# A change to a kernel

A Trainium2 kernel in Tile for eight cores. Each change is traced through the code before it is run; then its result is given, and at the end why.

## The inputs

From the reference program:

~~~python
D_MODEL = 1024
BATCH = 1
SEQ = 1024
DEPTH = 1
PLE_DIM = 256
N_DIFF_HEADS = 8
DIFF_HEAD_DIM = 64
DIFF_V_DIM = 2 * DIFF_HEAD_DIM
N_RET_HEADS = 4
RET_KEY_DIM = 128
RET_VAL_DIM = 2 * RET_KEY_DIM
D_FF = 4 * D_MODEL
Q_BLOCK = 128
RET_CHUNK = 128
EPS = 1e-6
DIFF_QK_W = N_DIFF_HEADS * 2 * DIFF_HEAD_DIM
DIFF_V_W = N_DIFF_HEADS * DIFF_V_DIM
RET_QK_W = N_RET_HEADS * RET_KEY_DIM
RET_V_W = N_RET_HEADS * RET_VAL_DIM
IN_SPLITS = (DIFF_QK_W, DIFF_QK_W, DIFF_V_W,
             RET_QK_W, RET_QK_W, RET_V_W, RET_V_W,
             D_MODEL, D_MODEL)
D_IN = sum(IN_SPLITS)
kernel_name = "hybrid_diffattn_retention_gated_block"
_drawn_inputs = setup_float32
def setup_float32(seed: int = 0) -> dict:
    key = jax.random.key(0)
    ks = jax.random.split(key, 24)
    f32 = jnp.float32
    nrm = lambda k, shape, s: (jax.random.normal(k, shape, f32) * s)
    gain = lambda k, shape: 1.0 + 0.02 * jax.random.normal(k, shape, f32)
    L = DEPTH
    return {
        "x": nrm(ks[0], (BATCH, SEQ, D_MODEL), 1.0),
        "p": nrm(ks[1], (DEPTH, BATCH, SEQ, PLE_DIM), 1.0),
        "g_mix": gain(ks[2], (L, D_MODEL)),
        "w_in": nrm(ks[3], (L, D_MODEL, D_IN), D_MODEL ** -0.5),
        "lam_q1": nrm(ks[4], (L, DIFF_HEAD_DIM), 0.1),
        "lam_k1": nrm(ks[5], (L, DIFF_HEAD_DIM), 0.1),
        "lam_q2": nrm(ks[6], (L, DIFF_HEAD_DIM), 0.1),
        "lam_k2": nrm(ks[7], (L, DIFF_HEAD_DIM), 0.1),
        "g_diff_sub": gain(ks[8], (L, DIFF_V_DIM)),
        "g_ret_sub": gain(ks[9], (L, N_RET_HEADS, RET_VAL_DIM)),
        "w_branch_diff": nrm(ks[10], (L, DIFF_V_W, D_MODEL), DIFF_V_W ** -0.5),
        "w_branch_ret": nrm(ks[11], (L, RET_V_W, D_MODEL), RET_V_W ** -0.5),
        "w_out": nrm(ks[12], (L, D_MODEL, D_MODEL), D_MODEL ** -0.5),
        "g_mlp": gain(ks[13], (L, D_MODEL)),
        "w_ff1": nrm(ks[14], (L, D_MODEL, D_FF), D_MODEL ** -0.5),
        "w_ff2": nrm(ks[15], (L, D_FF, D_MODEL), D_FF ** -0.5),
        "g_ple": gain(ks[16], (L, D_MODEL)),
        "w_ple_gate": nrm(ks[17], (L, D_MODEL, D_MODEL), D_MODEL ** -0.5),
        "w_ple": nrm(ks[18], (L, PLE_DIM, D_MODEL), PLE_DIM ** -0.5),
        "g_final": gain(ks[19], (D_MODEL,)),
    }
def setup_float32(seed=0):
    import zlib
    import numpy as np
    out = dict(_drawn_inputs(seed))
    spreads = {}
    factors = {'g_mix': 2.93,
     'lam_k1': 4.391,
     'lam_q2': 4.605,
     'g_diff_sub': 178.721,
     'g_ret_sub': 75.953,
     'g_mlp': 10.022,
     'g_ple': 200.0,
     'g_final': 22.994,
     'p': 8.0,
     'w_ple_gate': 8.0,
     'w_ple': 8.0}
    for name, (base, spread) in spreads.items():
        noise = np.random.default_rng([zlib.crc32(name.encode()), seed]).standard_normal(out[name].shape)
        drawn = base * np.exp(spread * noise) if base else spread * noise
        out[name] = __import__('jax').numpy.asarray(drawn.astype(out[name].dtype))
    for name, factor in factors.items():
        out[name] = (out[name] * factor).astype(out[name].dtype)
    return out
def setup_inputs():
    return {k: jnp.asarray(v).astype(jnp.bfloat16) for k, v in setup_float32(0).items()}
~~~

## The kernel

This version passes the check below.

~~~python
import numpy as np
import concourse.bass as bass
import concourse.tile as tile
from concourse import mybir
F32 = mybir.dt.float32
F16 = mybir.dt.float16
BF16 = mybir.dt.bfloat16
ACT = mybir.ActivationFunctionType
ALU = mybir.AluOpType
GROUPS = [list(range(8))]
EPS = 1e-6
P = 128
NT = 8
def input_shard_spec():
    return {}
def _tables():
    f = np.float64
    ident = np.eye(P, dtype=np.float16)
    q = np.arange(P)[:, None].astype(f)
    u = np.arange(1024)[None, :].astype(f)
    bias = np.zeros((8, P, 1024), np.float16)
    for h in range(8):
        slope = 2.0 ** (-(h + 1))
        dist = q + 896 - u
        bias[h] = np.where(dist >= 0, -slope * dist, -60000.0).astype(np.float16)
    m = np.arange(P).astype(f)
    dm = np.zeros((8, P, P), np.float16)
    cst = np.zeros((8, P, 4), np.float32)
    for c in range(8):
        g = np.log(1.0 - 2.0 ** (-5.0 - (c // 2)))
        dm[c] = np.where(m[None, :] >= m[:, None], np.exp(-g * (m[:, None] + 1)), 0.0)
        cst[c, :, 0] = np.exp(g * (P - 1 - m))
        cst[c, :, 1] = np.exp(g * (m + 1))
        cst[c, :, 2] = np.exp(g * P)
    return ident, bias, dm, cst
def kernel(tc, ins, outs):
    nc = tc.nc
    out = outs[0]
    ident_np, bias_np, dm_np, cst_np = _tables()
    ident_d = nc.inline_tensor(ident_np, name="ident_tab")
    bias_d = nc.inline_tensor(bias_np, name="bias_tab")
    dm_d = nc.inline_tensor(dm_np, name="dm_tab")
    cst_d = nc.inline_tensor(cst_np, name="cst_tab")
    pid = nc.sync.partition_id()
    w_in = ins["w_in"]
    from contextlib import ExitStack
    with ExitStack() as st:
        const = st.enter_context(tc.sbuf_pool(name="const", bufs=1))
        ring = st.enter_context(tc.sbuf_pool(name="ring", bufs=7))
        work = st.enter_context(tc.sbuf_pool(name="work", bufs=2))
        attn_stack = ExitStack()
        small = st.enter_context(tc.sbuf_pool(name="small", bufs=4))
        attn = attn_stack.enter_context(tc.sbuf_pool(name="attn", bufs=1))
        big = st.enter_context(tc.psum_pool(name="big", bufs=2))
        mm = st.enter_context(tc.psum_pool(name="mm", bufs=4))
        def wtile(dt=BF16):
            return ring.tile([P, NT, 1024], dt, name="w", tag="w")
        def load_w(src, cols=None):
            t = wtile()
            nc.sync.dma_start(out=t[:], in_=src.rearrange("(k p) c -> p k c", p=P))
            return t
        ident = const.tile([P, P], F16, name="ident")
        nc.sync.dma_start(out=ident[:], in_=ident_d[:, :])
        gmix = attn.tile([P, 1024], BF16, name="gmix")
        nc.sync.dma_start(out=gmix[:], in_=ins["g_mix"][0, :].partition_broadcast(P))
        xs = []
        for t in range(NT):
            xt = work.tile([P, 1024], BF16, name="xt", tag="xt", bufs=2)
            nc.sync.dma_start(out=xt[:], in_=ins["x"][0, t * P:(t + 1) * P, :])
            xs.append(xt)
        def w_sec(dst, off):
            nc.sync.dma_start(
                out=dst, in_=w_in[0, :, bass.ds(off, P)].rearrange("(k p) c -> p k c", p=P)
            )
        wa = wtile()
        head = pid // 2
        odd = pid % 2
        w_sec(wa[:, :, 0:128], pid * 128)
        w_sec(wa[:, :, 128:256], pid * 128 + 1024)
        w_sec(wa[:, :, 256:384], head * 128 + 3072)
        w_sec(wa[:, :, 384:512], head * 128 + 3584)
        w_sec(wa[:, :, 512:640], pid * 128 + 2048)
        w_sec(wa[:, :, 640:768], pid * 128 + 4096)
        w_sec(wa[:, :, 768:896], head * 256 + odd * (-128) + 4224)
        w_sec(wa[:, :, 896:1024], pid * 128 + 5120)
        biasT = attn.tile([P, 1024], F16, name="biasT")
        nc.sync.dma_start(out=biasT[:], in_=bias_d[bass.ds(pid, 1), :, :].rearrange("o p f -> p (o f)"))
        dmT = attn.tile([P, P], F16, name="dmT")
        nc.sync.dma_start(out=dmT[:], in_=dm_d[bass.ds(pid, 1), :, :].rearrange("o p f -> p (o f)"))
        cst = const.tile([P, 4], F32, name="cst")
        nc.sync.dma_start(out=cst[:], in_=cst_d[bass.ds(pid, 1), :, :].rearrange("o p f -> p (o f)"))
        kdec, qdec, cdec = cst[:, 0:1], cst[:, 1:2], cst[:, 2:3]
        lamt = const.tile([P, 4, 64], BF16, name="lamt")
        for j, n in enumerate(("lam_q1", "lam_k1", "lam_q2", "lam_k2")):
            nc.sync.dma_start(out=lamt[:, j, :], in_=ins[n][0, :].partition_broadcast(P))
        gcol = const.tile([P, 2], BF16, name="gcol")
        nc.sync.dma_start(out=gcol[:, 0:1], in_=ins["g_diff_sub"][0, :].rearrange("(p o) -> p o", o=1))
        nc.sync.dma_start(
            out=gcol[:, 1:2],
            in_=ins["g_ret_sub"].rearrange("l h v -> (l h v)")[bass.ds(pid * 128, 128)].rearrange("(p o) -> p o", o=1),
        )
        xown = const.tile([P, 1024], BF16, name="xown")
        nc.sync.dma_start(out=xown[:], in_=ins["x"][0, bass.ds(pid * 128, 128), :])
        pown = const.tile([P, 256], BF16, name="pown")
        nc.sync.dma_start(out=pown[:], in_=ins["p"][0, 0, bass.ds(pid * 128, 128), :])
        wga = load_w(w_in[0, :, 6144:7168])
        wgr = load_w(w_in[0, :, 7168:8192])
        wbr = load_w(ins["w_branch_ret"][0, :, :])
        wbd = load_w(ins["w_branch_diff"][0, :, :])
        wpl = const.tile([P, 2, 1024], BF16, name="wpl")
        nc.sync.dma_start(out=wpl[:], in_=ins["w_ple"][0, :, :].rearrange("(k p) c -> p k c", p=P))
        gbc = {}
        for n in ("g_mlp", "g_ple"):
            gbc[n] = const.tile([P, 1024], BF16, name=n)
            nc.sync.dma_start(out=gbc[n][:], in_=ins[n][0, :].partition_broadcast(P))
        gbc["g_final"] = const.tile([P, 1024], BF16, name="g_final")
        nc.sync.dma_start(out=gbc["g_final"][:], in_=ins["g_final"][:].partition_broadcast(P))
        mhalf = const.tile([P, 1], F32, name="mhalf")
        nc.vector.memset(mhalf[:], -0.5)
        gc32 = const.tile([P, 2], F32, name="gc32")
        nc.vector.tensor_scalar(gc32[:, 0:1], gcol[:, 0:1], 0.8, None, ALU.mult)
        nc.vector.tensor_copy(gc32[:, 1:2], gcol[:, 1:2])
        lprod = const.tile([P, 2, 64], F32, name="lprod")
        lsum = const.tile([P, 2], F32, name="lsum")
        for j in range(2):
            nc.vector.tensor_tensor(lprod[:, j, :], lamt[:, 2 * j, :], lamt[:, 2 * j + 1, :], ALU.mult)
        nc.vector.reduce_sum(lsum[:], lprod[:], axis=mybir.AxisListType.X)
        lexp = const.tile([P, 2], F32, name="lexp")
        nc.scalar.activation(lexp[:], lsum[:], ACT.Exp)
        neglam = const.tile([P, 1], F32, name="neglam")
        nc.vector.scalar_tensor_tensor(neglam[:], lexp[:, 1:2], -0.2, lexp[:, 0:1], ALU.add, ALU.subtract)
        def rstd_of(ss, n, name):
            r = small.tile([P, 1], F32, name=name)
            nc.vector.tensor_scalar(r[:], ss, 1.0 / n, EPS, ALU.mult, ALU.add)
            nc.gpsimd.tensor_tensor(r[:], r[:], mhalf[:], ALU.pow)
            return r
        hT = wtile(F16)
        def transpose8(dst, src):
            pt = mm.tile([P, NT, P], F16, name="pt", tag="mm")
            for k in range(NT):
                nc.tensor.transpose(pt[:, k, :], src[:, k * P:(k + 1) * P], ident[:])
            nc.scalar.copy(dst[:, 0:4], pt[:, 0:4])
            nc.vector.tensor_copy(dst[:, 4:8], pt[:, 4:8])
        for t in range(NT):
            sq = work.tile([P, 1024], BF16, name="sq", tag="sq", bufs=1)
            ss = small.tile([P, 1], F32, name="ss")
            nc.scalar.activation(sq[:], xs[t][:], ACT.Square, accum_out=ss[:])
            r = rstd_of(ss[:], 1024, "r")
            h = work.tile([P, 1024], F16, name="h", tag="h")
            nc.vector.scalar_tensor_tensor(h[:], xs[t][:], r[:], gmix[:], ALU.mult, ALU.mult)
            transpose8(hT[:, :, t * P:(t + 1) * P], h)
        pidv = nc.vector.partition_id()
        hown = const.tile([P, NT, P], F16, name="hown")
        nc.vector.tensor_copy(hown[:], hT[:, :, bass.ds(pidv * 128, 128)])
        qz = attn.tile([P, 2, 1024], F16, name="qz")
        nc.gpsimd.memset(qz[64:128, 0, :], 0.0)
        nc.gpsimd.memset(qz[0:64, 1, :], 0.0)
        kT = attn.tile([P, 1024], F16, name="kT")
        qrT = attn.tile([P, 1024], F16, name="qrT")
        krT = attn.tile([P, 1024], F16, name="krT")
        vv = attn.tile([P, NT, P], F16, name="vv")
        vr = attn.tile([P, NT, 256], F16, name="vr")
        sil = attn.tile([P, NT, P], F16, name="sil")
        def projT(j, c):
            ps = mm.tile([P, 512], F32, name="ps", tag="mm")
            for k in range(NT):
                nc.tensor.matmul(ps[:], wa[:, k, j * P:(j + 1) * P], hT[:, k, c * 512:(c + 1) * 512],
                                 start=(k == 0), stop=(k == NT - 1))
            return ps
        for c in range(2):
            cs = slice(c * 512, (c + 1) * 512)
            ps = projT(2, c)
            nc.scalar.copy(qrT[:, cs], ps[:])
            ps = projT(3, c)
            nc.scalar.activation(krT[:, cs], ps[:], ACT.Copy, scale=float(128 ** -0.5))
            for t in range(c * 4, c * 4 + 4):
                ps = mm.tile([P, 512], F32, name="ps", tag="mm")
                for k in range(NT):
                    nc.tensor.matmul(ps[:], hT[:, k, t * P:(t + 1) * P], wa[:, k, 512:1024],
                                     start=(k == 0), stop=(k == NT - 1))
                nc.scalar.copy(vv[:, t, :], ps[:, 0:128])
                nc.vector.tensor_copy(vr[:, t, :], ps[:, 128:384])
                th = attn.tile([P, P], F32, name="th", tag="th", bufs=2)
                nc.scalar.activation(th[:], ps[:, 384:512], ACT.Tanh, scale=0.5)
                nc.vector.tensor_scalar(th[:], th[:], 0.5, 0.5, ALU.mult, ALU.add)
                nc.vector.tensor_tensor(sil[:, t, :], ps[:, 384:512], th[:], ALU.mult)
            ps = projT(0, c)
            nc.scalar.activation(qz[0:64, 0, cs], ps[0:64, :], ACT.Copy, scale=0.125)
            nc.vector.tensor_scalar(qz[64:128, 1, cs], ps[64:128, :], 0.125, None, ALU.mult)
            ps = projT(1, c)
            nc.vector.tensor_copy(kT[:, cs], ps[:])
        yrT = attn.tile([P, NT, P], F16, name="yrT")
        yrA = const.tile([P, NT, P], F16, name="yrA")
        R = attn.tile([P, 256], F32, name="R")
        for i in range(NT):
            cs = slice(i * P, (i + 1) * P)
            ps = mm.tile([P, P], F32, name="ps", tag="mm")
            nc.tensor.matmul(ps[:], krT[:, cs], qrT[:, cs], start=True, stop=True)
            s16 = attn.tile([P, P], F16, name="s16", tag="s16", bufs=2)
            nc.vector.tensor_tensor(s16[:], ps[:], dmT[:], ALU.mult)
            po = mm.tile([P, 256], F32, name="po", tag="mm")
            nc.tensor.matmul(po[:], s16[:], vr[:, i, :], start=True, stop=(i == 0))
            if i > 0:
                nc.tensor.matmul(po[:], qrT[:, cs], R16[:], start=False, stop=True)
            if i < NT - 1:
                pk = mm.tile([P, P], F16, name="pk", tag="mm")
                nc.tensor.transpose(pk[:], krT[:, cs], ident[:])
                kd = attn.tile([P, P], F16, name="kd", tag="kd", bufs=2)
                nc.scalar.activation(kd[:], pk[:], ACT.Copy, scale=kdec)
                pr = mm.tile([P, 256], F32, name="pr", tag="mm")
                nc.tensor.matmul(pr[:], kd[:], vr[:, i, :], start=True, stop=True)
                if i == 0:
                    nc.vector.tensor_copy(R[:], pr[:])
                else:
                    nc.vector.scalar_tensor_tensor(R[:], R[:], cdec, pr[:], ALU.mult, ALU.add)
                R16 = attn.tile([P, 256], F16, name="R16", tag="R16", bufs=2)
                nc.gpsimd.tensor_copy(R16[:], R[:])
            sq2 = attn.tile([P, 256], F32, name="sq2", tag="sq2", bufs=2)
            ss = small.tile([P, 1], F32, name="ss")
            nc.scalar.activation(sq2[:], po[:], ACT.Square, scale=qdec, accum_out=ss[:])
            r = rstd_of(ss[:], 256, "r")
            nc.vector.tensor_tensor(r[:], r[:], qdec, ALU.mult)
            y16 = attn.tile([P, P], F16, name="y16", tag="y16", bufs=2)
            nc.vector.scalar_tensor_tensor(y16[:], po[:, 0:128], r[:], sil[:, i, :], ALU.mult, ALU.mult)
            pt = mm.tile([P, P], F16, name="pt2", tag="mm")
            nc.tensor.transpose(pt[:], y16[:], ident[:])
            nc.scalar.activation(yrT[:, i, :], pt[:], ACT.Copy, scale=gc32[:, 1:2])
        def a2a(dst, src):
            with tc.collective(replica_groups=GROUPS, shared_outs=[dst[:]], sems=1) as cc:
                (recv,) = cc.sems
                inc = cc.remote_dma_broadcast_einops(dst[:], src[:], remote_sem=recv, rearrange="R p S f -> S p R f")
                cc.wait_inc(recv, inc, acquire=[dst[:]])
        a2a(yrA, yrT)
        yaT = attn.tile([P, NT, P], F16, name="yaT")
        yaA = const.tile([P, NT, P], F16, name="yaA")
        for i in range(NT):
            n = (i + 1) * P
            l2 = small.tile([P, 2], F32, name="l2")
            pexp = []
            for c in range(2):
                sc = big.tile([P, 1024], F32, name="sc", tag="big")
                for n0 in range(0, n, 512):
                    n1 = min(n, n0 + 512)
                    nc.tensor.matmul(sc[:, n0:n1], qz[:, c, i * P:(i + 1) * P], kT[:, n0:n1], start=True, stop=True)
                mx = small.tile([P, 1], F32, name="mx")
                nc.vector.tensor_tensor_reduce(
                    out=sc[:, :n], in0=sc[:, :n], in1=biasT[:, 1024 - n:], scale=-1.0, scalar=3.0e38,
                    op0=ALU.add, op1=ALU.min, accum_out=mx[:])
                pe = attn.tile([P, 1024], F16, name="pe", tag="pe", bufs=4)
                nc.scalar.activation(pe[:, :n], sc[:, :n], ACT.Exp, scale=-1.0, bias=mx[:], accum_out=l2[:, c:c + 1])
                pexp.append(pe)
            rec = small.tile([P, 2], F32, name="rec")
            nc.vector.reciprocal(rec[:], l2[:])
            dg = attn.tile([P, 2, P], F16, name="dg", tag="dg", bufs=2)
            nc.vector.tensor_scalar(dg[:, 0, :], ident[:], rec[:, 0:1], None, ALU.mult)
            nc.vector.tensor_scalar(dg[:, 1, :], ident[:], rec[:, 1:2], neglam[:], ALU.mult, ALU.mult)
            aT = attn.tile([P, NT, P], F16, name="aT", tag="aT", bufs=2)
            for g in range(0, i + 1, 4):
                g1 = min(i + 1, g + 4)
                pa = mm.tile([P, 4, P], F32, name="pa", tag="mm")
                for k in range(g, g1):
                    for c in range(2):
                        nc.tensor.matmul(pa[:, k - g, :], pexp[c][:, k * P:(k + 1) * P], dg[:, c, :],
                                         start=(c == 0), stop=(c == 1))
                nc.any.tensor_copy(aT[:, g:g1, :], pa[:, 0:g1 - g, :])
            po = mm.tile([P, P], F32, name="po", tag="mm")
            for k in range(i + 1):
                nc.tensor.matmul(po[:], aT[:, k, :], vv[:, k, :], start=(k == 0), stop=(k == i))
            sq2 = attn.tile([P, 256], F32, name="sq2", tag="sq2", bufs=2)
            ss = small.tile([P, 1], F32, name="ss")
            nc.scalar.activation(sq2[:, 0:128], po[:], ACT.Square, accum_out=ss[:])
            r = rstd_of(ss[:], 128, "r")
            y16 = attn.tile([P, P], F16, name="y16", tag="y16", bufs=2)
            nc.vector.tensor_scalar(y16[:], po[:], r[:], None, ALU.mult)
            pt = mm.tile([P, P], F16, name="pt2", tag="mm")
            nc.tensor.transpose(pt[:], y16[:], ident[:])
            nc.scalar.activation(yaT[:, i, :], pt[:], ACT.Copy, scale=gc32[:, 0:1])
        a2a(yaA, yaT)
        attn_stack.close()
        late = st.enter_context(tc.sbuf_pool(name="late", bufs=1, reuse_waits="tile"))
        def rowmm(lhs, w, half, nk=NT):
            ps = mm.tile([P, 512], F32, name="ps", tag="mm")
            for k in range(nk):
                nc.tensor.matmul(ps[:], lhs[:, k, :], w[:, k, half * 512:(half + 1) * 512],
                                 start=(k == 0), stop=(k == nk - 1))
            return ps
        sg = const.tile([P, 2, 1024], F16, name="sg")
        for j, w in enumerate((wga, wgr)):
            for hf in range(2):
                ps = rowmm(hown, w, hf)
                d = sg[:, j, hf * 512:(hf + 1) * 512]
                nc.scalar.activation(d, ps[:], ACT.Tanh, scale=0.5)
                nc.vector.tensor_scalar(d, d, 0.5, 0.5, ALU.mult, ALU.add)
        pp = const.tile([P, 1024], F32, name="pp")
        p16 = const.tile([P, 256], F16, name="p16")
        nc.vector.tensor_copy(p16[:], pown[:])
        ppt = mm.tile([P, 2, P], F16, name="ppt", tag="mm")
        for k in range(2):
            nc.tensor.transpose(ppt[:, k, :], p16[:, k * P:(k + 1) * P], ident[:])
        pT = const.tile([P, 2, P], F16, name="pT")
        nc.vector.tensor_copy(pT[:], ppt[:])
        for hf in range(2):
            ps = rowmm(pT, wpl, hf, nk=2)
            nc.scalar.copy(pp[:, hf * 512:(hf + 1) * 512], ps[:])
        wo = load_w(ins["w_out"][0, :, :])
        wf1 = [load_w(ins["w_ff1"][0, :, j * 1024:(j + 1) * 1024]) for j in range(4)]
        wf2 = [load_w(ins["w_ff2"][0, j * 1024:(j + 1) * 1024, :]) for j in range(4)]
        wpg = load_w(ins["w_ple_gate"][0, :, :])
        mixed = late.tile([P, 1024], F32, name="mixed")
        for hf in range(2):
            s = slice(hf * 512, (hf + 1) * 512)
            ps = rowmm(yrA, wbr, hf)
            nc.vector.tensor_tensor(mixed[:, s], ps[:], sg[:, 1, s], ALU.mult)
        m16 = late.tile([P, 1024], F16, name="m16")
        for hf in range(2):
            s = slice(hf * 512, (hf + 1) * 512)
            ps = rowmm(yaA, wbd, hf)
            tmp = late.tile([P, 512], F32, name="tmp", tag="tmp", bufs=2)
            nc.vector.tensor_tensor(tmp[:], ps[:], sg[:, 0, s], ALU.mult)
            nc.vector.tensor_tensor(m16[:, s], tmp[:], mixed[:, s], ALU.add)
        rowT = late.tile([P, NT, P], F16, name="rowT")
        transpose8(rowT, m16)
        x1 = late.tile([P, 1024], F32, name="x1")
        for hf in range(2):
            s = slice(hf * 512, (hf + 1) * 512)
            ps = rowmm(rowT, wo, hf)
            nc.vector.tensor_tensor(x1[:, s], ps[:], xown[:, s], ALU.add)
        def norm_rows(dst, src, g):
            sq = work.tile([P, 1024], BF16, name="sq", tag="sq", bufs=1)
            ss = small.tile([P, 1], F32, name="ss")
            nc.scalar.activation(sq[:], src[:], ACT.Square, accum_out=ss[:])
            r = rstd_of(ss[:], 1024, "r")
            nc.vector.scalar_tensor_tensor(dst[:], src[:], r[:], gbc[g][:], ALU.mult, ALU.mult)
        h2 = work.tile([P, 1024], F16, name="h", tag="h")
        norm_rows(h2, x1, "g_mlp")
        h2T = late.tile([P, NT, P], F16, name="h2T")
        transpose8(h2T, h2)
        fT = late.tile([P, 32, P], F16, name="fT")
        for b in range(8):
            ps = mm.tile([P, 4, P], F32, name="ps", tag="mm")
            for j in range(4):
                f = b * 4 + j
                for k in range(NT):
                    nc.tensor.matmul(ps[:, j, :], wf1[f // 8][:, k, (f % 8) * P:(f % 8 + 1) * P], h2T[:, k, :],
                                     start=(k == 0), stop=(k == NT - 1))
            rl = late.tile([P, 4, P], F32, name="rl", tag="rl", bufs=2)
            nc.scalar.activation(rl[:], ps[:], ACT.Relu)
            nc.vector.tensor_tensor(fT[:, b * 4:b * 4 + 4, :], rl[:], rl[:], ALU.mult)
        x2 = late.tile([P, 1024], F32, name="x2")
        px = big.tile([P, 2, 512], F32, name="px", tag="big")
        for f in range(32):
            for hf in range(2):
                nc.tensor.matmul(px[:, hf, :], fT[:, f, :], wf2[f // 8][:, f % 8, hf * 512:(hf + 1) * 512],
                                 start=(f == 0), stop=(f == 31))
        for hf in range(2):
            s = slice(hf * 512, (hf + 1) * 512)
            nc.vector.tensor_tensor(x2[:, s], px[:, hf, :], x1[:, s], ALU.add)
        h3 = work.tile([P, 1024], F16, name="h", tag="h")
        norm_rows(h3, x2, "g_ple")
        h3T = late.tile([P, NT, P], F16, name="h3T")
        transpose8(h3T, h3)
        x3 = late.tile([P, 1024], F32, name="x3")
        for hf in range(2):
            s = slice(hf * 512, (hf + 1) * 512)
            ps = rowmm(h3T, wpg, hf)
            gt = late.tile([P, 512], F32, name="tmp", tag="tmp", bufs=2)
            nc.scalar.activation(gt[:], ps[:], ACT.Tanh, scale=0.5)
            nc.vector.tensor_scalar(gt[:], gt[:], 0.5, 0.5, ALU.mult, ALU.add)
            nc.vector.tensor_tensor(gt[:], gt[:], pp[:, s], ALU.mult)
            nc.vector.tensor_tensor(x3[:, s], gt[:], x2[:, s], ALU.add)
        yo = late.tile([P, 1024], BF16, name="yo")
        norm_rows(yo, x3, "g_final")
        every = ring.tile([P, NT, 1024], BF16, name="every", tag="w")
        with tc.collective(replica_groups=GROUPS, shared_outs=[every[:]], sems=1) as cc:
            (recv,) = cc.sems
            inc = cc.remote_dma_broadcast_einops(every[:], yo[:], remote_sem=recv, repeat="R p f -> S p R f")
            cc.wait_inc(recv, inc, acquire=[every[:]])
        nc.sync.dma_start(out=out[0].rearrange("(r p) f -> p r f", p=P), in_=every[:])
~~~

## The check

Each version is built for the chip and then run in the instruction-level simulator with its race detector on. The run must end, and the outputs must be finite and agree with the reference within bounds. A version can fail by a data race, a semaphore race, a deadlock, NaN or inf, wrong values, a read of memory that it has not written, or a refusal by the build. The simulator fills memory that was never written with NaN and refuses most reads of bytes that still belong to an earlier tile. Tile gives a tile its slot at its first write; tiles of one tag take their slots in the order in which the code first writes them, while other ready work may be reordered; a deadlock over slots is found when the kernel is built. The race detector takes semaphore waits and drains, with what follows from them, as order. Queue order serves between TensorE's matmuls and transposes, except in the row-tile case below; on another engine it does not order a compute instruction's write after an earlier compute instruction's read, whatever the distance. It also counts as data races, when nothing orders them, two engines on one PSUM bank and 32-partition quadrant, reads included; two matmuls from different row tiles of one tiling mode into one bank and quadrant; and two Pool instructions in which different Q7 cores both read or both write the same 16 partitions, the cores being counted from each operand's start partition. A wait on an engine's compute instruction covers its earlier compute instructions. Most reads of SBUF or PSUM bytes last written under another tensor's name are refused, padding included.

## Change 1, to the kernel above

~~~diff
--- before.py
+++ after.py
@@ -1,4 +1,5 @@
 import numpy as np
+from contextlib import ExitStack
 import concourse.bass as bass
 import concourse.tile as tile
 from concourse import mybir
@@ -43,152 +44,232 @@
     cst_d = nc.inline_tensor(cst_np, name="cst_tab")
     pid = nc.sync.partition_id()
     w_in = ins["w_in"]
-    from contextlib import ExitStack
     with ExitStack() as st:
         const = st.enter_context(tc.sbuf_pool(name="const", bufs=1))
-        ring = st.enter_context(tc.sbuf_pool(name="ring", bufs=7))
+        ring = st.enter_context(tc.sbuf_pool(name="ring", bufs=15))
         work = st.enter_context(tc.sbuf_pool(name="work", bufs=2))
+        small = st.enter_context(tc.sbuf_pool(name="small", bufs=4))
         attn_stack = ExitStack()
-        small = st.enter_context(tc.sbuf_pool(name="small", bufs=4))
         attn = attn_stack.enter_context(tc.sbuf_pool(name="attn", bufs=1))
         big = st.enter_context(tc.psum_pool(name="big", bufs=2))
-        mm = st.enter_context(tc.psum_pool(name="mm", bufs=4))
-        def wtile(dt=BF16):
-            return ring.tile([P, NT, 1024], dt, name="w", tag="w")
-        def load_w(src, cols=None):
-            t = wtile()
-            nc.sync.dma_start(out=t[:], in_=src.rearrange("(k p) c -> p k c", p=P))
-            return t
-        ident = const.tile([P, P], F16, name="ident")
-        nc.sync.dma_start(out=ident[:], in_=ident_d[:, :])
-        gmix = attn.tile([P, 1024], BF16, name="gmix")
-        nc.sync.dma_start(out=gmix[:], in_=ins["g_mix"][0, :].partition_broadcast(P))
-        xs = []
-        for t in range(NT):
-            xt = work.tile([P, 1024], BF16, name="xt", tag="xt", bufs=2)
-            nc.sync.dma_start(out=xt[:], in_=ins["x"][0, t * P:(t + 1) * P, :])
-            xs.append(xt)
+        mm = st.enter_context(tc.psum_pool(name="mm", bufs=2))
+        at = st.enter_context(tc.psum_pool(name="at", bufs=2))
+        def slot(shape, dt=BF16):
+            return ring.tile(shape, dt, name="w", tag="w")
+        def load_cols(src):
+            r = []
+            for j in range(src.shape[1] // 512):
+                t = slot([P, NT, 512])
+                nc.sync.dma_start(out=t[:], in_=src[:, j * 512:(j + 1) * 512].rearrange("(k p) c -> p k c", p=P))
+                r.append(t)
+            return r
+        def load_rows(src):
+            r = []
+            for j in range(src.shape[0] // 512):
+                t = slot([P, 4, 1024])
+                nc.sync.dma_start(out=t[:], in_=src[j * 512:(j + 1) * 512, :].rearrange("(k p) c -> p k c", p=P))
+                r.append(t)
+            return r
         def w_sec(dst, off):
             nc.sync.dma_start(
                 out=dst, in_=w_in[0, :, bass.ds(off, P)].rearrange("(k p) c -> p k c", p=P)
             )
-        wa = wtile()
         head = pid // 2
         odd = pid % 2
-        w_sec(wa[:, :, 0:128], pid * 128)
-        w_sec(wa[:, :, 128:256], pid * 128 + 1024)
-        w_sec(wa[:, :, 256:384], head * 128 + 3072)
-        w_sec(wa[:, :, 384:512], head * 128 + 3584)
-        w_sec(wa[:, :, 512:640], pid * 128 + 2048)
-        w_sec(wa[:, :, 640:768], pid * 128 + 4096)
-        w_sec(wa[:, :, 768:896], head * 256 + odd * (-128) + 4224)
-        w_sec(wa[:, :, 896:1024], pid * 128 + 5120)
+        ident = const.tile([P, P], F16, name="ident")
+        gmix = attn.tile([P, 1024], BF16, name="gmix")
+        xs = [slot([P, 4, 1024]) for _ in range(2)]
+        def load_x(t):
+            nc.sync.dma_start(out=xs[t // 4][:, t % 4, :], in_=ins["x"][0, t * P:(t + 1) * P, :])
+        load_x(0)
+        nc.sync.dma_start(out=ident[:], in_=ident_d[:, :])
+        nc.sync.dma_start(out=gmix[:], in_=ins["g_mix"][0, :].partition_broadcast(P))
+        for t in range(1, 4):
+            load_x(t)
+        wq = slot([P, NT, 384])
+        w_sec(wq[:, :, 0:128], pid * 128)
+        w_sec(wq[:, :, 128:256], pid * 128 + 1024)
+        for t in range(4, 8):
+            load_x(t)
+        w_sec(wq[:, :, 256:384], pid * 128 + 2048)
         biasT = attn.tile([P, 1024], F16, name="biasT")
         nc.sync.dma_start(out=biasT[:], in_=bias_d[bass.ds(pid, 1), :, :].rearrange("o p f -> p (o f)"))
+        lamt = const.tile([P, 4, 64], BF16, name="lamt")
+        for j, n in enumerate(("lam_q1", "lam_k1", "lam_q2", "lam_k2")):
+            nc.sync.dma_start(out=lamt[:, j, :], in_=ins[n][0, :].partition_broadcast(P))
+        wr = slot([P, NT, 256])
+        w_sec(wr[:, :, 0:128], head * 128 + 3072)
+        w_sec(wr[:, :, 128:256], head * 128 + 3584)
+        wv = slot([P, NT, 384])
+        w_sec(wv[:, :, 0:128], pid * 128 + 4096)
+        w_sec(wv[:, :, 128:256], head * 256 + odd * (-128) + 4224)
+        w_sec(wv[:, :, 256:384], pid * 128 + 5120)
         dmT = attn.tile([P, P], F16, name="dmT")
         nc.sync.dma_start(out=dmT[:], in_=dm_d[bass.ds(pid, 1), :, :].rearrange("o p f -> p (o f)"))
         cst = const.tile([P, 4], F32, name="cst")
         nc.sync.dma_start(out=cst[:], in_=cst_d[bass.ds(pid, 1), :, :].rearrange("o p f -> p (o f)"))
         kdec, qdec, cdec = cst[:, 0:1], cst[:, 1:2], cst[:, 2:3]
-        lamt = const.tile([P, 4, 64], BF16, name="lamt")
-        for j, n in enumerate(("lam_q1", "lam_k1", "lam_q2", "lam_k2")):
-            nc.sync.dma_start(out=lamt[:, j, :], in_=ins[n][0, :].partition_broadcast(P))
         gcol = const.tile([P, 2], BF16, name="gcol")
         nc.sync.dma_start(out=gcol[:, 0:1], in_=ins["g_diff_sub"][0, :].rearrange("(p o) -> p o", o=1))
         nc.sync.dma_start(
             out=gcol[:, 1:2],
             in_=ins["g_ret_sub"].rearrange("l h v -> (l h v)")[bass.ds(pid * 128, 128)].rearrange("(p o) -> p o", o=1),
         )
+        hT = [slot([P, NT, 512], F16) for _ in range(2)]
         xown = const.tile([P, 1024], BF16, name="xown")
         nc.sync.dma_start(out=xown[:], in_=ins["x"][0, bass.ds(pid * 128, 128), :])
         pown = const.tile([P, 256], BF16, name="pown")
         nc.sync.dma_start(out=pown[:], in_=ins["p"][0, 0, bass.ds(pid * 128, 128), :])
-        wga = load_w(w_in[0, :, 6144:7168])
-        wgr = load_w(w_in[0, :, 7168:8192])
-        wbr = load_w(ins["w_branch_ret"][0, :, :])
-        wbd = load_w(ins["w_branch_diff"][0, :, :])
+        wga = load_cols(w_in[0, :, 6144:7168])
+        wgr = load_cols(w_in[0, :, 7168:8192])
         wpl = const.tile([P, 2, 1024], BF16, name="wpl")
         nc.sync.dma_start(out=wpl[:], in_=ins["w_ple"][0, :, :].rearrange("(k p) c -> p k c", p=P))
+        wbr = load_cols(ins["w_branch_ret"][0, :, :])
+        wbd = load_cols(ins["w_branch_diff"][0, :, :])
         gbc = {}
-        for n in ("g_mlp", "g_ple"):
+        for n in ("g_mlp", "g_ple", "g_final"):
             gbc[n] = const.tile([P, 1024], BF16, name=n)
-            nc.sync.dma_start(out=gbc[n][:], in_=ins[n][0, :].partition_broadcast(P))
-        gbc["g_final"] = const.tile([P, 1024], BF16, name="g_final")
-        nc.sync.dma_start(out=gbc["g_final"][:], in_=ins["g_final"][:].partition_broadcast(P))
+            src = ins[n][:] if n == "g_final" else ins[n][0, :]
+            nc.sync.dma_start(out=gbc[n][:], in_=src.partition_broadcast(P))
+        wo = load_cols(ins["w_out"][0, :, :])
+        wf1 = load_cols(ins["w_ff1"][0, :, :])
+        wf2 = load_rows(ins["w_ff2"][0, :, :])
+        wpg = load_cols(ins["w_ple_gate"][0, :, :])
         mhalf = const.tile([P, 1], F32, name="mhalf")
         nc.vector.memset(mhalf[:], -0.5)
         gc32 = const.tile([P, 2], F32, name="gc32")
-        nc.vector.tensor_scalar(gc32[:, 0:1], gcol[:, 0:1], 0.8, None, ALU.mult)
-        nc.vector.tensor_copy(gc32[:, 1:2], gcol[:, 1:2])
         lprod = const.tile([P, 2, 64], F32, name="lprod")
         lsum = const.tile([P, 2], F32, name="lsum")
-        for j in range(2):
-            nc.vector.tensor_tensor(lprod[:, j, :], lamt[:, 2 * j, :], lamt[:, 2 * j + 1, :], ALU.mult)
-        nc.vector.reduce_sum(lsum[:], lprod[:], axis=mybir.AxisListType.X)
         lexp = const.tile([P, 2], F32, name="lexp")
-        nc.scalar.activation(lexp[:], lsum[:], ACT.Exp)
         neglam = const.tile([P, 1], F32, name="neglam")
-        nc.vector.scalar_tensor_tensor(neglam[:], lexp[:, 1:2], -0.2, lexp[:, 0:1], ALU.add, ALU.subtract)
         def rstd_of(ss, n, name):
             r = small.tile([P, 1], F32, name=name)
             nc.vector.tensor_scalar(r[:], ss, 1.0 / n, EPS, ALU.mult, ALU.add)
             nc.gpsimd.tensor_tensor(r[:], r[:], mhalf[:], ALU.pow)
             return r
-        hT = wtile(F16)
         def transpose8(dst, src):
-            pt = mm.tile([P, NT, P], F16, name="pt", tag="mm")
+            pt = at.tile([P, NT, P], F16, name="pt", tag="at")
             for k in range(NT):
                 nc.tensor.transpose(pt[:, k, :], src[:, k * P:(k + 1) * P], ident[:])
             nc.scalar.copy(dst[:, 0:4], pt[:, 0:4])
             nc.vector.tensor_copy(dst[:, 4:8], pt[:, 4:8])
-        for t in range(NT):
-            sq = work.tile([P, 1024], BF16, name="sq", tag="sq", bufs=1)
-            ss = small.tile([P, 1], F32, name="ss")
-            nc.scalar.activation(sq[:], xs[t][:], ACT.Square, accum_out=ss[:])
-            r = rstd_of(ss[:], 1024, "r")
-            h = work.tile([P, 1024], F16, name="h", tag="h")
-            nc.vector.scalar_tensor_tensor(h[:], xs[t][:], r[:], gmix[:], ALU.mult, ALU.mult)
-            transpose8(hT[:, :, t * P:(t + 1) * P], h)
-        pidv = nc.vector.partition_id()
-        hown = const.tile([P, NT, P], F16, name="hown")
-        nc.vector.tensor_copy(hown[:], hT[:, :, bass.ds(pidv * 128, 128)])
         qz = attn.tile([P, 2, 1024], F16, name="qz")
         nc.gpsimd.memset(qz[64:128, 0, :], 0.0)
         nc.gpsimd.memset(qz[0:64, 1, :], 0.0)
         kT = attn.tile([P, 1024], F16, name="kT")
+        vv = attn.tile([P, NT, P], F16, name="vv")
         qrT = attn.tile([P, 1024], F16, name="qrT")
         krT = attn.tile([P, 1024], F16, name="krT")
-        vv = attn.tile([P, NT, P], F16, name="vv")
         vr = attn.tile([P, NT, 256], F16, name="vr")
         sil = attn.tile([P, NT, P], F16, name="sil")
-        def projT(j, c):
+        def projT(w, j, c):
             ps = mm.tile([P, 512], F32, name="ps", tag="mm")
             for k in range(NT):
-                nc.tensor.matmul(ps[:], wa[:, k, j * P:(j + 1) * P], hT[:, k, c * 512:(c + 1) * 512],
+                nc.tensor.matmul(ps[:], w[:, k, j * P:(j + 1) * P], hT[c][:, k, :],
                                  start=(k == 0), stop=(k == NT - 1))
             return ps
         for c in range(2):
             cs = slice(c * 512, (c + 1) * 512)
-            ps = projT(2, c)
+            for t in range(c * 4, c * 4 + 4):
+                xt = xs[c][:, t % 4, :]
+                sq = work.tile([P, 1024], BF16, name="sq", tag="sq", bufs=1)
+                ss = small.tile([P, 1], F32, name="ss")
+                nc.scalar.activation(sq[:], xt, ACT.Square, accum_out=ss[:])
+                r = rstd_of(ss[:], 1024, "r")
+                h = work.tile([P, 1024], F16, name="h", tag="h")
+                nc.vector.scalar_tensor_tensor(h[:], xt, r[:], gmix[:], ALU.mult, ALU.mult)
+                transpose8(hT[c][:, :, (t % 4) * P:(t % 4 + 1) * P], h)
+            ps = projT(wq, 0, c)
+            nc.scalar.activation(qz[0:64, 0, cs], ps[0:64, :], ACT.Copy, scale=0.125)
+            nc.vector.tensor_scalar(qz[64:128, 1, cs], ps[64:128, :], 0.125, None, ALU.mult)
+            ps = projT(wq, 1, c)
+            nc.scalar.copy(kT[:, cs], ps[:])
+            ps = mm.tile([P, 4, P], F32, name="ps", tag="mm")
+            for t in range(4):
+                for k in range(NT):
+                    nc.tensor.matmul(ps[:, t, :], hT[c][:, k, t * P:(t + 1) * P], wq[:, k, 256:384],
+                                     start=(k == 0), stop=(k == NT - 1))
+            nc.vector.tensor_copy(vv[:, c * 4:c * 4 + 4, :], ps[:])
+        hown = const.tile([P, NT, P], F16, name="hown")
+        nc.vector.tensor_scalar(gc32[:, 0:1], gcol[:, 0:1], 0.8, None, ALU.mult)
+        nc.vector.tensor_copy(gc32[:, 1:2], gcol[:, 1:2])
+        for j in range(2):
+            nc.vector.tensor_tensor(lprod[:, j, :], lamt[:, 2 * j, :], lamt[:, 2 * j + 1, :], ALU.mult)
+        nc.vector.reduce_sum(lsum[:], lprod[:], axis=mybir.AxisListType.X)
+        nc.scalar.activation(lexp[:], lsum[:], ACT.Exp)
+        nc.vector.scalar_tensor_tensor(neglam[:], lexp[:, 1:2], -0.2, lexp[:, 0:1], ALU.add, ALU.subtract)
+        yaT = attn.tile([P, NT, P], F16, name="yaT")
+        yaA = const.tile([P, NT, P], F16, name="yaA")
+        def att_scores(i):
+            n = (i + 1) * P
+            l2 = small.tile([P, 2], F32, name="l2")
+            pexp = []
+            for c in range(2):
+                sc = big.tile([P, 1024], F32, name="sc", tag="big")
+                for n0 in range(0, n, 512):
+                    n1 = min(n, n0 + 512)
+                    nc.tensor.matmul(sc[:, n0:n1], qz[:, c, i * P:(i + 1) * P], kT[:, n0:n1], start=True, stop=True)
+                mx = small.tile([P, 1], F32, name="mx")
+                nc.vector.tensor_tensor_reduce(
+                    out=sc[:, :n], in0=sc[:, :n], in1=biasT[:, 1024 - n:], scale=-1.0, scalar=3.0e38,
+                    op0=ALU.add, op1=ALU.min, accum_out=mx[:])
+                pe = attn.tile([P, 1024], F16, name="pe", tag="pe", bufs=4)
+                nc.scalar.activation(pe[:, :n], sc[:, :n], ACT.Exp, scale=-1.0, bias=mx[:], accum_out=l2[:, c:c + 1])
+                pexp.append(pe)
+            return pexp, l2
+        def att_out(i, pexp, l2):
+            n = (i + 1) * P
+            rec = small.tile([P, 2], F32, name="rec")
+            nc.vector.reciprocal(rec[:], l2[:])
+            p0, p1 = pexp
+            nc.vector.tensor_scalar(p0[:, :n], p0[:, :n], rec[:, 0:1], None, ALU.mult)
+            nc.vector.tensor_scalar(p1[:, :n], p1[:, :n], rec[:, 1:2], neglam[:], ALU.mult, ALU.mult)
+            nc.vector.tensor_tensor(p0[:, :n], p0[:, :n], p1[:, :n], ALU.add)
+            aT = attn.tile([P, NT, P], F16, name="aT", tag="aT", bufs=2)
+            pa = at.tile([P, NT, P], F16, name="pa", tag="at")
+            for k in range(i + 1):
+                nc.tensor.transpose(pa[:, k, :], p0[:, k * P:(k + 1) * P], ident[:])
+            nc.scalar.copy(aT[:, 0:i + 1, :], pa[:, 0:i + 1, :])
+            po = at.tile([P, P], F32, name="po", tag="at")
+            for k in range(i + 1):
+                nc.tensor.matmul(po[:], aT[:, k, :], vv[:, k, :], start=(k == 0), stop=(k == i))
+            sq2 = attn.tile([P, 256], F32, name="sq2", tag="sq2", bufs=2)
+            ss = small.tile([P, 1], F32, name="ss")
+            nc.scalar.activation(sq2[:, 0:128], po[:], ACT.Square, accum_out=ss[:])
+            r = rstd_of(ss[:], 128, "r")
+            y16 = attn.tile([P, P], F16, name="y16", tag="y16", bufs=2)
+            nc.vector.tensor_scalar(y16[:], po[:], r[:], None, ALU.mult)
+            pt = at.tile([P, P], F16, name="pt2", tag="at")
+            nc.tensor.transpose(pt[:], y16[:], ident[:])
+            nc.scalar.activation(yaT[:, i, :], pt[:], ACT.Copy, scale=gc32[:, 0:1])
+        prev = None
+        for i in range(NT):
+            cur = att_scores(i)
+            if prev is not None:
+                att_out(i - 1, *prev)
+            prev = cur
+        att_out(NT - 1, *prev)
+        def a2a(dst, src):
+            with tc.collective(replica_groups=GROUPS, shared_outs=[dst[:]], sems=1) as cc:
+                (recv,) = cc.sems
+                inc = cc.remote_dma_broadcast_einops(dst[:], src[:], remote_sem=recv, rearrange="R p S f -> S p R f")
+                cc.wait_inc(recv, inc, acquire=[dst[:]])
+        for c in range(2):
+            cs = slice(c * 512, (c + 1) * 512)
+            ps = projT(wr, 0, c)
             nc.scalar.copy(qrT[:, cs], ps[:])
-            ps = projT(3, c)
+            ps = projT(wr, 1, c)
             nc.scalar.activation(krT[:, cs], ps[:], ACT.Copy, scale=float(128 ** -0.5))
             for t in range(c * 4, c * 4 + 4):
                 ps = mm.tile([P, 512], F32, name="ps", tag="mm")
                 for k in range(NT):
-                    nc.tensor.matmul(ps[:], hT[:, k, t * P:(t + 1) * P], wa[:, k, 512:1024],
+                    nc.tensor.matmul(ps[:, 0:384], hT[c][:, k, (t % 4) * P:(t % 4 + 1) * P], wv[:, k, :],
                                      start=(k == 0), stop=(k == NT - 1))
-                nc.scalar.copy(vv[:, t, :], ps[:, 0:128])
-                nc.vector.tensor_copy(vr[:, t, :], ps[:, 128:384])
+                nc.scalar.copy(vr[:, t, :], ps[:, 0:256])
                 th = attn.tile([P, P], F32, name="th", tag="th", bufs=2)
-                nc.scalar.activation(th[:], ps[:, 384:512], ACT.Tanh, scale=0.5)
+                nc.scalar.activation(th[:], ps[:, 256:384], ACT.Tanh, scale=0.5)
                 nc.vector.tensor_scalar(th[:], th[:], 0.5, 0.5, ALU.mult, ALU.add)
-                nc.vector.tensor_tensor(sil[:, t, :], ps[:, 384:512], th[:], ALU.mult)
-            ps = projT(0, c)
-            nc.scalar.activation(qz[0:64, 0, cs], ps[0:64, :], ACT.Copy, scale=0.125)
-            nc.vector.tensor_scalar(qz[64:128, 1, cs], ps[64:128, :], 0.125, None, ALU.mult)
-            ps = projT(1, c)
-            nc.vector.tensor_copy(kT[:, cs], ps[:])
+                nc.vector.tensor_tensor(sil[:, t, :], ps[:, 256:384], th[:], ALU.mult)
         yrT = attn.tile([P, NT, P], F16, name="yrT")
         yrA = const.tile([P, NT, P], F16, name="yrA")
         R = attn.tile([P, 256], F32, name="R")
@@ -225,64 +306,17 @@
             pt = mm.tile([P, P], F16, name="pt2", tag="mm")
             nc.tensor.transpose(pt[:], y16[:], ident[:])
             nc.scalar.activation(yrT[:, i, :], pt[:], ACT.Copy, scale=gc32[:, 1:2])
-        def a2a(dst, src):
-            with tc.collective(replica_groups=GROUPS, shared_outs=[dst[:]], sems=1) as cc:
-                (recv,) = cc.sems
-                inc = cc.remote_dma_broadcast_einops(dst[:], src[:], remote_sem=recv, rearrange="R p S f -> S p R f")
-                cc.wait_inc(recv, inc, acquire=[dst[:]])
-        a2a(yrA, yrT)
-        yaT = attn.tile([P, NT, P], F16, name="yaT")
-        yaA = const.tile([P, NT, P], F16, name="yaA")
-        for i in range(NT):
-            n = (i + 1) * P
-            l2 = small.tile([P, 2], F32, name="l2")
-            pexp = []
-            for c in range(2):
-                sc = big.tile([P, 1024], F32, name="sc", tag="big")
-                for n0 in range(0, n, 512):
-                    n1 = min(n, n0 + 512)
-                    nc.tensor.matmul(sc[:, n0:n1], qz[:, c, i * P:(i + 1) * P], kT[:, n0:n1], start=True, stop=True)
-                mx = small.tile([P, 1], F32, name="mx")
-                nc.vector.tensor_tensor_reduce(
-                    out=sc[:, :n], in0=sc[:, :n], in1=biasT[:, 1024 - n:], scale=-1.0, scalar=3.0e38,
-                    op0=ALU.add, op1=ALU.min, accum_out=mx[:])
-                pe = attn.tile([P, 1024], F16, name="pe", tag="pe", bufs=4)
-                nc.scalar.activation(pe[:, :n], sc[:, :n], ACT.Exp, scale=-1.0, bias=mx[:], accum_out=l2[:, c:c + 1])
-                pexp.append(pe)
-            rec = small.tile([P, 2], F32, name="rec")
-            nc.vector.reciprocal(rec[:], l2[:])
-            dg = attn.tile([P, 2, P], F16, name="dg", tag="dg", bufs=2)
-            nc.vector.tensor_scalar(dg[:, 0, :], ident[:], rec[:, 0:1], None, ALU.mult)
-            nc.vector.tensor_scalar(dg[:, 1, :], ident[:], rec[:, 1:2], neglam[:], ALU.mult, ALU.mult)
-            aT = attn.tile([P, NT, P], F16, name="aT", tag="aT", bufs=2)
-            for g in range(0, i + 1, 4):
-                g1 = min(i + 1, g + 4)
-                pa = mm.tile([P, 4, P], F32, name="pa", tag="mm")
-                for k in range(g, g1):
-                    for c in range(2):
-                        nc.tensor.matmul(pa[:, k - g, :], pexp[c][:, k * P:(k + 1) * P], dg[:, c, :],
-                                         start=(c == 0), stop=(c == 1))
-                nc.any.tensor_copy(aT[:, g:g1, :], pa[:, 0:g1 - g, :])
-            po = mm.tile([P, P], F32, name="po", tag="mm")
-            for k in range(i + 1):
-                nc.tensor.matmul(po[:], aT[:, k, :], vv[:, k, :], start=(k == 0), stop=(k == i))
-            sq2 = attn.tile([P, 256], F32, name="sq2", tag="sq2", bufs=2)
-            ss = small.tile([P, 1], F32, name="ss")
-            nc.scalar.activation(sq2[:, 0:128], po[:], ACT.Square, accum_out=ss[:])
-            r = rstd_of(ss[:], 128, "r")
-            y16 = attn.tile([P, P], F16, name="y16", tag="y16", bufs=2)
-            nc.vector.tensor_scalar(y16[:], po[:], r[:], None, ALU.mult)
-            pt = mm.tile([P, P], F16, name="pt2", tag="mm")
-            nc.tensor.transpose(pt[:], y16[:], ident[:])
-            nc.scalar.activation(yaT[:, i, :], pt[:], ACT.Copy, scale=gc32[:, 0:1])
-        a2a(yaA, yaT)
-        attn_stack.close()
-        late = st.enter_context(tc.sbuf_pool(name="late", bufs=1, reuse_waits="tile"))
-        def rowmm(lhs, w, half, nk=NT):
+        xo = work.tile([P, 1024], BF16, name="sq", tag="sq", bufs=1)
+        ss = small.tile([P, 1], F32, name="ss")
+        nc.scalar.activation(xo[:], xown[:], ACT.Square, accum_out=ss[:])
+        r = rstd_of(ss[:], 1024, "r")
+        h = work.tile([P, 1024], F16, name="h", tag="h")
+        nc.vector.scalar_tensor_tensor(h[:], xown[:], r[:], gmix[:], ALU.mult, ALU.mult)
+        transpose8(hown, h)
+        def rowmm(lhs, ws, half, nk=NT):
             ps = mm.tile([P, 512], F32, name="ps", tag="mm")
             for k in range(nk):
-                nc.tensor.matmul(ps[:], lhs[:, k, :], w[:, k, half * 512:(half + 1) * 512],
-                                 start=(k == 0), stop=(k == nk - 1))
+                nc.tensor.matmul(ps[:], lhs[:, k, :], ws[half][:, k, :], start=(k == 0), stop=(k == nk - 1))
             return ps
         sg = const.tile([P, 2, 1024], F16, name="sg")
         for j, w in enumerate((wga, wgr)):
@@ -300,23 +334,23 @@
         pT = const.tile([P, 2, P], F16, name="pT")
         nc.vector.tensor_copy(pT[:], ppt[:])
         for hf in range(2):
-            ps = rowmm(pT, wpl, hf, nk=2)
+            ps = rowmm(pT, [wpl[:, :, 0:512], wpl[:, :, 512:1024]], hf, nk=2)
             nc.scalar.copy(pp[:, hf * 512:(hf + 1) * 512], ps[:])
-        wo = load_w(ins["w_out"][0, :, :])
-        wf1 = [load_w(ins["w_ff1"][0, :, j * 1024:(j + 1) * 1024]) for j in range(4)]
-        wf2 = [load_w(ins["w_ff2"][0, j * 1024:(j + 1) * 1024, :]) for j in range(4)]
-        wpg = load_w(ins["w_ple_gate"][0, :, :])
+        a2a(yaA, yaT)
+        a2a(yrA, yrT)
+        attn_stack.close()
+        late = st.enter_context(tc.sbuf_pool(name="late", bufs=1, reuse_waits="tile"))
         mixed = late.tile([P, 1024], F32, name="mixed")
+        m16 = late.tile([P, 1024], F16, name="m16")
+        for hf in range(2):
+            s = slice(hf * 512, (hf + 1) * 512)
+            ps = rowmm(yaA, wbd, hf)
+            nc.vector.tensor_tensor(mixed[:, s], ps[:], sg[:, 0, s], ALU.mult)
         for hf in range(2):
             s = slice(hf * 512, (hf + 1) * 512)
             ps = rowmm(yrA, wbr, hf)
-            nc.vector.tensor_tensor(mixed[:, s], ps[:], sg[:, 1, s], ALU.mult)
-        m16 = late.tile([P, 1024], F16, name="m16")
-        for hf in range(2):
-            s = slice(hf * 512, (hf + 1) * 512)
-            ps = rowmm(yaA, wbd, hf)
             tmp = late.tile([P, 512], F32, name="tmp", tag="tmp", bufs=2)
-            nc.vector.tensor_tensor(tmp[:], ps[:], sg[:, 0, s], ALU.mult)
+            nc.vector.tensor_tensor(tmp[:], ps[:], sg[:, 1, s], ALU.mult)
             nc.vector.tensor_tensor(m16[:, s], tmp[:], mixed[:, s], ALU.add)
         rowT = late.tile([P, NT, P], F16, name="rowT")
         transpose8(rowT, m16)
@@ -339,9 +373,8 @@
         for b in range(8):
             ps = mm.tile([P, 4, P], F32, name="ps", tag="mm")
             for j in range(4):
-                f = b * 4 + j
                 for k in range(NT):
-                    nc.tensor.matmul(ps[:, j, :], wf1[f // 8][:, k, (f % 8) * P:(f % 8 + 1) * P], h2T[:, k, :],
+                    nc.tensor.matmul(ps[:, j, :], wf1[b][:, k, j * P:(j + 1) * P], h2T[:, k, :],
                                      start=(k == 0), stop=(k == NT - 1))
             rl = late.tile([P, 4, P], F32, name="rl", tag="rl", bufs=2)
             nc.scalar.activation(rl[:], ps[:], ACT.Relu)
@@ -350,7 +383,7 @@
         px = big.tile([P, 2, 512], F32, name="px", tag="big")
         for f in range(32):
             for hf in range(2):
-                nc.tensor.matmul(px[:, hf, :], fT[:, f, :], wf2[f // 8][:, f % 8, hf * 512:(hf + 1) * 512],
+                nc.tensor.matmul(px[:, hf, :], fT[:, f, :], wf2[f // 4][:, f % 4, hf * 512:(hf + 1) * 512],
                                  start=(f == 0), stop=(f == 31))
         for hf in range(2):
             s = slice(hf * 512, (hf + 1) * 512)
@@ -363,16 +396,18 @@
         for hf in range(2):
             s = slice(hf * 512, (hf + 1) * 512)
             ps = rowmm(h3T, wpg, hf)
-            gt = late.tile([P, 512], F32, name="tmp", tag="tmp", bufs=2)
+            gt = late.tile([P, 512], F32, name="gt", tag="tmp", bufs=2)
             nc.scalar.activation(gt[:], ps[:], ACT.Tanh, scale=0.5)
             nc.vector.tensor_scalar(gt[:], gt[:], 0.5, 0.5, ALU.mult, ALU.add)
             nc.vector.tensor_tensor(gt[:], gt[:], pp[:, s], ALU.mult)
             nc.vector.tensor_tensor(x3[:, s], gt[:], x2[:, s], ALU.add)
         yo = late.tile([P, 1024], BF16, name="yo")
         norm_rows(yo, x3, "g_final")
-        every = ring.tile([P, NT, 1024], BF16, name="every", tag="w")
-        with tc.collective(replica_groups=GROUPS, shared_outs=[every[:]], sems=1) as cc:
-            (recv,) = cc.sems
-            inc = cc.remote_dma_broadcast_einops(every[:], yo[:], remote_sem=recv, repeat="R p f -> S p R f")
-            cc.wait_inc(recv, inc, acquire=[every[:]])
-        nc.sync.dma_start(out=out[0].rearrange("(r p) f -> p r f", p=P), in_=every[:])
+        every = [slot([P, NT, 512]) for _ in range(2)]
+        with tc.collective(replica_groups=GROUPS, shared_outs=[e[:] for e in every], sems=2) as cc:
+            for hf in range(2):
+                inc = cc.remote_dma_broadcast_einops(
+                    every[hf][:], yo[:, hf * 512:(hf + 1) * 512], remote_sem=cc.sems[hf], repeat="R p f -> S p R f")
+                cc.wait_inc(cc.sems[hf], inc, acquire=[every[hf][:]])
+        for hf in range(2):
+            nc.sync.dma_start(out=out[0, :, hf * 512:(hf + 1) * 512].rearrange("(r p) f -> p r f", p=P), in_=every[hf][:])
~~~

### Trace

1. The diff, hunk by hunk.
 - Import of ExitStack moves up.
 - `ring` goes from 7 slots of 16 KiB to `bufs=15`; `small` opens before `attn_stack`.
 - PSUM: `mm` drops from 4 to 2, new pool `at` with 2.
 - `load_cols`/`load_rows` replace `load_w`: pieces `[P, NT, 512]` or `[P, 4, 1024]` in tag "w".
 - `xs` moves from tag "xt" into two ring slots; `wa` splits into `wq`, `wr`, `wv`.
 - `hT` becomes two `slot([P, NT, 512], F16)`. The loads of `wo`, `wf1`, `wf2`, `wpg` move up, before any compute.
 - Norm, q/k/v projection and attention come first; attention is split into `att_scores`/`att_out` with in-place updates of `pe`; retention projections follow.
 - `hown` is recomputed from `xown`; `rowmm` takes a list of pieces.
 - Both `a2a` calls move to just before `attn_stack.close()`; the mix order swaps.
 - FFN indices change; `every` becomes two slots and two semaphores.

2. Ring slot size. `[P, 8, 512]` in a 2-byte type is 8192 B per partition, and `[P, 4, 1024]` is also 8192 B. `wq`/`wv` need 8*384*2 = 6144 B and `wr` 4096 B. The slot is 8192 B, so the ring holds 15*8192 = 122880 B, against 7*16384 = 114688 B before.

3. Does SBUF still fit? Const: 256+512+2048+512+4096+6144+512+3*2048+4096+4096+512+512 = 29440, plus seven tiny tiles at about 32 B each, 29664. Work: h 4096, sq 2048 = 6144. Small: five tags of 4 slots, about 640. Attn: gmix, biasT, kT, vv, qrT, krT, sil, yaT, yrT at 2048 each = 18432; qz 4096, vr 4096, dmT 256, R 1024, pe 8192, aT 4096, sq2 2048, y16 512, th 1024, s16 512, kd 512, R16 1024, total 45824. The sum is 205152 B. The Trainium skill's SBUF page gives about 208 KiB usable, 212992 B. About 7.7 KiB remain. `late` adds up to 43008 B, below the attn space that it follows. Space closes.

4. PSUM banks: `big` 2 slots of 4 KiB = 4 banks, `mm` 2, `at` 2, in all 8. `pt` and `pa` are `[P, 8, 128]` F16 = 2048 B, one bank each. This fits exactly.

5. The ring order: which tiles take a slot when? A tile takes its slot at its first write, so `hT = [slot([P, NT, 512], F16) for _ in range(2)]` takes none where it stands. Its first writer is `nc.scalar.copy(dst[:, 0:4], pt[:, 0:4])` in `transpose8(hT[c]...)`, which comes in the code after every weight load. The order of first writes for tag "w" is:
 - 1 `xs[0]` (load_x(0)), 2 `wq`, 3 `xs[1]`, 4 `wr`, 5 `wv`;
 - 6-7 `wga`, 8-9 `wgr`, 10-11 `wbr`, 12-13 `wbd`, 14-15 `wo`;
 - 16-23 `wf1`, 24-31 `wf2`, 32-33 `wpg`;
 - 34 `hT[0]`, 35 `hT[1]`.
 The first 15 fill the ring. `hT[0]` stands 34th.

6. Can the 16th to 33rd get slots before `hT[0]` exists? Eighteen of the earlier tiles' slots must be released and refilled first.
 - `xs[0]`: its readers are the Square and the `scalar_tensor_tensor` into `h` for t = 0..3. h0 and h1 take the two "h" slots. Their transposes go to pt0 and pt1, the two "at" slots. Those transposes read only `h` and `ident`, so h0 and h1 free up and h2, h3 can be written. `xs[0]` is then released, and `wf1[0]` (16th) gets its slot.
 - `wf1[1]` (17th) needs one more release. `xs[1]` is read by t = 4..7. h4 needs the "h" slot of h2, freed only when h2's transposes into pt2 have run. pt2 needs an "at" slot, which pt0 gives up only after `nc.scalar.copy(dst[:, 0:4], pt[:, 0:4])` and its vector partner have written `hT[0]`.
 - Those copies need the 34th slot.

7. Does any other ring tile release without `hT`? `wq` is read by `projT(wq, 0, c)` with `hT[c][:, k, :]` as moving operand, and by the v matmuls with `hT[c]` stationary. `wr` and `wv` are used only against `hT[c]`. `wga`/`wgr` are read in `rowmm(hown, w, hf)`; `hown` is now built from `xown`, so the question is whether that path could run early. It needs `transpose8(hown, h)`, whose `pt` is a later "at" tile and whose `h` is a later "h" tile. Tiles of one tag are first written in code order, so that `pt` comes after pt2..pt7 and the attention tiles. It is blocked behind the same copies. `wbr`/`wbd` need `yrA`/`yaA`, products of attention and retention, and `wo` needs `rowT`. None releases early.

8. Could reordering save it? Other ready work may move, but first writes within tag "w" keep code order, so `hT[0]` cannot step ahead of `wf1[1]`. The cycle is: `wf1[1]` waits for a release; every remaining holder waits, directly or through pt2, for `hT[0]`; `hT[0]` waits its turn behind `wf1[1]` and the sixteen weight tiles after it. The old version wrote `wa`, four weights and `hT`, six tiles in seven slots, and placed the `wo`, `wf1`, `wf2`, `wpg` loads after the attention code, so the cycle is new.

9. Remaining places, briefly.
 - `att_out` rewrites `p0`, `p1` in SBUF on VectorE with pointer scalars from `rec` and `neglam`; all start at partition 0 and were written earlier in code.
 - `pe` has 4 slots: two pairs live at once, which is exactly enough for the one-step pipeline.
 - `l2`, `mx`, `rec`, `ss`, `r` with 4 slots: two `l2` live at most.
 - In "at", each `att_out` uses `pa`, `po`, `pt2` in turn; `pa` is freed by the copy to `aT` before `pt2` is needed.
 - In retention, "mm" with 2 slots runs ps, po, pk, pr, pt2: `po` holds one slot while pk and pr pass through the other. R16 from trip i-1 is ready before `po`'s second matmul. No cycle there.

10. Indices. `wf1[b][:, k, j * P:(j + 1) * P]` covers column b*512 + j*128, which is the old f*128. `wf2[f // 4][:, f % 4, ...]` is row f*128. `rowmm` uses `ws[half][:, k, :]`, 512 columns. `hown` from `xown` repeats the norm of the core's own rows, with the same gain. The final gather writes two halves, each on its own semaphore. These agree with the old values.

11. Weighing. Space, banks and indices close. The ring order does not: with 15 slots, 33 tiles are first written before `hT[0]`, and only one of the holders can be released without it. This holds on every schedule and is met while slots are assigned, before any simulation, so any numeric or race question comes later. The forecast is a deadlock over ring slots, found by the build.

Verdict before the run: it deadlocks (chance of passing: 4 in 100).

### Result

The version deadlocked.

~~~text
concourse.bass_interp.DeadlockException: Deadlock detected!
Tile pt_291 (needed by I-292, InstMatmult from kernel.py::153) is waiting for a slot of tag 'at' of pool 'at' (bufs=2); all of that tag's slots are held by pt_253, pt_272.
Tile h_382 (needed by I-383, InstTensorScalarPtr from kernel.py::180) is waiting for a slot of tag 'h' (without tag= or offset=, a tile's tag is its name) of pool 'work' (bufs=2); all of that tag's slots are held by h_289, h_308.
Tile w_195 (needed by I-196, InstDMACopy from kernel.py::63) is waiting for a slot of tag 'w' (without tag= or offset=, a tile's tag is its name) of pool 'ring' (bufs=15); all of that tag's slots are held by w_123, w_130, w_145, w_148, w_165, w_167, w_169, w_171, w_175, w_177, w_179, w_181, w_189, w_191, w_193.
If the tiles on a line above must be live at the same time, raise bufs= for their tag or give some of them another tag.
Core 0, ins I-198, InstDMACopy from kernel.py::63 deadlocked waiting for instruction I-196, InstDMACopy from kernel.py::63 to start in instruction I-198
Core 0, ins I-200, InstDMACopy from kernel.py::63 deadlocked waiting for instruction I-198, InstDMACopy from kernel.py::63 to start in instruction I-200
Core 0, ins I-210, InstDMACopy from kernel.py::70 deadlocked waiting for instruction I-208, InstDMACopy from kernel.py::63 to start in instruction I-210
Core 0, ins I-212, InstDMACopy from kernel.py::70 deadlocked waiting for instruction I-210, InstDMACopy from kernel.py::70 to start in instruction I-212
Core 0, ins I-214, InstDMACopy from kernel.py::70 deadlocked waiting for instruction I-212, InstDMACopy from kernel.py::70 to start in instruction I-214
~~~

## Trying a fix

Steps 5 to 8 found this: w_195 is the sixteenth tile of tag 'w', wf1's first; pt_253 and pt_272 are the two "at" tiles whose copies need hT[0]'s slot, so pt_291 starves. A repair must first-write both hT tiles within the fifteen slots.

~~~diff
--- before.py
+++ after.py
@@ -132,8 +132,4 @@
             src = ins[n][:] if n == "g_final" else ins[n][0, :]
             nc.sync.dma_start(out=gbc[n][:], in_=src.partition_broadcast(P))
-        wo = load_cols(ins["w_out"][0, :, :])
-        wf1 = load_cols(ins["w_ff1"][0, :, :])
-        wf2 = load_rows(ins["w_ff2"][0, :, :])
-        wpg = load_cols(ins["w_ple_gate"][0, :, :])
         mhalf = const.tile([P, 1], F32, name="mhalf")
         nc.vector.memset(mhalf[:], -0.5)
@@ -191,4 +187,6 @@
                                      start=(k == 0), stop=(k == NT - 1))
             nc.vector.tensor_copy(vv[:, c * 4:c * 4 + 4, :], ps[:])
+        wo = load_cols(ins["w_out"][0, :, :])
+        wf1 = load_cols(ins["w_ff1"][0, :, :])
         hown = const.tile([P, NT, P], F16, name="hown")
         nc.vector.tensor_scalar(gc32[:, 0:1], gcol[:, 0:1], 0.8, None, ALU.mult)
@@ -339,4 +337,6 @@
         a2a(yaA, yaT)
         a2a(yrA, yrT)
+        wf2 = load_rows(ins["w_ff2"][0, :, :])
+        wpg = load_cols(ins["w_ple_gate"][0, :, :])
         attn_stack.close()
         late = st.enter_context(tc.sbuf_pool(name="late", bufs=1, reuse_waits="tile"))
~~~

Thirteen ring tiles precede hT, which makes exactly fifteen. wo and wf1 need ten releases; xs, wq, wr, wv, hT, wga and wgr give eleven without either exchange. The eleventh serves wf2[0], and wbd, wbr, wo and wf1 serve the rest in order, then every. Space and banks do not change. The risk is a second fault that the deadlock hid, in the two-slot mm pool, the late pool or the final gather with two semaphores; none shows in the code. Chance of passing: 85 in 100.

The patched version passed the check.

The run confirms that both `hT` tiles now get slots and that no second fault was hidden; it was not made on a chip. The patch cures the fault for the check. It gives up the early place of all four loads: `wo` and `wf1` follow the q/k/v projections, `wf2` and `wpg` both exchanges. Placing all four after the projections was not tried. The cause errs at "wf1's first": `w_195` is `wf1[1]`, the seventeenth tile, since `xs[0]` was released. Its "must" is too strict as well: `xs[0]` is released without `hT`, so `hT[0]` could also stand sixteenth, and `xs[1]` is released once `hT[0]` is written, so `hT[1]` could stand seventeenth. A tag of its own would also take `hT` out of this order, if the space allowed it.

## Why change 1 failed

The rule that decides is the check's own: a tile takes its slot at its first write, and tiles of one tag are first written in code order. In the version before the change, `wa`, four weights and `hT` made six tiles in seven slots of tag "w", and the loads of `wo`, `wf1`, `wf2` and `wpg` stood after the attention code, so `hT` had nothing to wait for.

On a chip. The build stops while the instructions are being ordered, so no program exists and nothing reaches a chip.

The trace in hindsight. The forecast was right. Steps 5 to 8 decided it and hold. The result settles the doubt in step 8 whether reordering could let `hT[0]` go ahead: it did not. Recounted, the space sums in step 3 (205152 and 43008 bytes) agree with the code. The message does not test the index and attention checks of steps 9 and 10; the patched version passed with those lines unchanged, and with `hT` and `every` still in tag "w" and 15 slots.

To carry over. When loads are hoisted ahead of compute in a pool tag shared with a computed tile, list the tag's tiles in order of first write and check that enough earlier ones can be released without that computed tile.
